# A change to a kernel

A Trainium2 kernel in Tile. Each change is traced through the code before it is run; then its result is given, and at the end why.

## The inputs

From the reference program:

~~~python
D_MODEL = 1024
BATCH = 1
SEQ = 1024
DEPTH = 1
GRID_W = 64
CTX_LEN = 256
N_MIXERS = 2
CONV_WIDTH = 3
GLA_HEADS = 4
GLA_DK_TOT = D_MODEL // 2
GLA_DV_TOT = D_MODEL
GLA_DK = GLA_DK_TOT // GLA_HEADS
GLA_DV = GLA_DV_TOT // GLA_HEADS
GLA_GATE_RANK = 16
GLA_TAU = 16.0
GLA_CHUNK = 64
D_FF = -(-8 * D_MODEL // (3 * 256)) * 256
N_ADA = 6
EPS = 1e-6
kernel_name = "hybrid_conv_gla_diffusion_trunk"
_drawn_inputs = setup_inputs
def setup_inputs(seed: int = 0) -> dict:
    key = jax.random.key(seed)
    ks = jax.random.split(key, 24)
    n_conv = (DEPTH + N_MIXERS - 1) // N_MIXERS
    n_gla = DEPTH // N_MIXERS
    nrm = lambda k, shape, s: jax.random.normal(k, shape, jnp.float32) * s
    d = D_MODEL
    return {
        "x": nrm(ks[0], (BATCH, SEQ, d), 1.0),
        "c": nrm(ks[1], (BATCH, d), 1.0),
        "ctx": nrm(ks[2], (BATCH, CTX_LEN, d), 1.0),
        "c_ctx": nrm(ks[3], (d,), 1.0),
        "ada_w": nrm(ks[4], (DEPTH, d, N_ADA * d), 0.5 * d ** -0.5),
        "ada_b": nrm(ks[5], (DEPTH, N_ADA * d), 0.01),
        "norm1_g": 1.0 + nrm(ks[6], (DEPTH, d), 0.02),
        "norm2_g": 1.0 + nrm(ks[7], (DEPTH, d), 0.02),
        "conv_w_in": nrm(ks[8], (n_conv, d, 3 * d), d ** -0.5),
        "conv_w": nrm(ks[9], (n_conv, CONV_WIDTH, d), CONV_WIDTH ** -0.5),
        "conv_w_out": nrm(ks[10], (n_conv, d, d), d ** -0.5),
        "gla_w_in": nrm(ks[11], (n_gla, d, 2 * GLA_DK_TOT + 2 * GLA_DV_TOT), d ** -0.5),
        "gla_b_r": nrm(ks[12], (n_gla, GLA_DV_TOT), 0.01),
        "gla_w_a1": nrm(ks[13], (n_gla, 2, d, GLA_GATE_RANK), d ** -0.5),
        "gla_w_a2": nrm(ks[14], (n_gla, 2, GLA_GATE_RANK, GLA_DK_TOT), GLA_GATE_RANK ** -0.5),
        "gla_b_a": nrm(ks[15], (n_gla, 2, GLA_DK_TOT), 0.01),
        "gla_norm_g": 1.0 + nrm(ks[16], (n_gla, GLA_DV), 0.02),
        "gla_w_out": nrm(ks[17], (n_gla, GLA_DV_TOT, d), GLA_DV_TOT ** -0.5),
        "ffn_w_in": nrm(ks[18], (DEPTH, d, 2 * D_FF), d ** -0.5),
        "ffn_w_out": nrm(ks[19], (DEPTH, D_FF, d), D_FF ** -0.5),
        "final_g": 1.0 + nrm(ks[20], (d,), 0.02),
    }
def setup_inputs(seed=0):
    import zlib
    import numpy as np
    out = dict(_drawn_inputs(seed))
    spreads = {}
    factors = {'ada_b': 3.418, 'norm1_g': 4.455, 'norm2_g': 34.029, 'final_g': 8.688}
    for name, (base, spread) in spreads.items():
        noise = np.random.default_rng([zlib.crc32(name.encode()), seed]).standard_normal(out[name].shape)
        drawn = base * np.exp(spread * noise) if base else spread * noise
        out[name] = __import__('jax').numpy.asarray(drawn.astype(out[name].dtype))
    for name, factor in factors.items():
        out[name] = (out[name] * factor).astype(out[name].dtype)
    return out
~~~

## The kernel

This version passes the check below.

~~~python
import itertools
from contextlib import ExitStack
import concourse.bass as bass
import concourse.tile as tile
from concourse import mybir
from concourse.masks import make_identity
from concourse._compat import with_exitstack
F32 = mybir.dt.float32
F32R = mybir.dt.float32r
AF = mybir.ActivationFunctionType
ALU = mybir.AluOpType
P = 128
H = 512
GRID_W = 64
EPS = 1e-6
TERMS = ((0, 0), (0, 1), (1, 0))
@with_exitstack
def trunk_kernel(ctx: ExitStack, tc: tile.TileContext, x, c, ada_w, ada_b, norm1_g, norm2_g,
                 conv_w_in, conv_w, conv_w_out, ffn_w_in, ffn_w_out, final_g, out):
    nc = tc.nc
    x, out = x[0], out[0]
    T, D = x.shape
    KD = D // P
    KH = KD // 2
    NT = T // P
    TH = H // P
    FF = ffn_w_out.shape[1]
    NF = FF // P
    FH = NF // 2
    ada_w = ada_w[0]
    conv_w_in, conv_w_out, conv_w = conv_w_in[0], conv_w_out[0], conv_w[0]
    ffn_w_in, ffn_w_out = ffn_w_in[0], ffn_w_out[0]
    cst = ctx.enter_context(tc.tile_pool(name="cst", bufs=1))
    sb = ctx.enter_context(tc.tile_pool(name="sb", bufs=1))
    dram = ctx.enter_context(tc.tile_pool(name="dram", bufs=1, space=bass.MemoryType.DRAM))
    psp = ctx.enter_context(tc.tile_pool(name="psp", bufs=8, space=bass.MemoryType.PSUM))
    def f(ap):
        return ap.bitcast(F32)
    def t_s(name, shape, dt=F32):
        return sb.tile(shape, dt, name=name, tag="s", bufs=32)
    def t_wop(name, shape):
        return sb.tile(shape, F32R, name=name, tag="wop", bufs=8)
    def t_wraw(name, shape):
        return sb.tile(shape, F32, name=name, tag="wraw", bufs=3)
    def t_T(name, shape):
        return sb.tile(shape, F32, name=name, tag="T", bufs=2)
    def t4(name):
        return sb.tile([P, D], F32, name=name, tag="t4", bufs=3)
    def t2(name):
        return sb.tile([P, H], F32, name=name, tag="t2", bufs=6)
    def tiny(name, n=1):
        return sb.tile([P, n], F32, name=name, tag="tiny", bufs=8)
    def bank(name):
        return psp.tile([P, H], F32, name=name, tag="ps")
    def split(hi, lo, raw):
        nc.scalar.copy(hi, raw)
        nc.vector.tensor_tensor(lo, raw, f(hi), op=ALU.subtract)
    def sub(o, a, b):
        nc.vector.tensor_tensor(o, a, b, op=ALU.subtract)
    def add(o, a, b):
        nc.vector.tensor_tensor(o, a, b, op=ALU.add)
    def mul(o, a, b):
        nc.vector.tensor_tensor(o, a, b, op=ALU.mult)
    ident = cst.tile([P, P], F32, name="ident")
    make_identity(nc, ident)
    ones = cst.tile([P, P], F32, name="ones")
    nc.gpsimd.memset(ones, 1.0)
    mhalf = cst.tile([P, 1], F32, name="mhalf")
    nc.gpsimd.memset(mhalf, -0.5)
    rows = t2("rows")[:, :P]
    nc.vector.memset(rows, 0.0)
    R_C, R_G1, R_G2, R_CW, R_AB = 0, KD, 2 * KD, 3 * KD, 6 * KD
    nc.sync.dma_start(rows[R_C:R_C + KD, :], c.rearrange("o (k p) -> (o k) p", p=P))
    nc.sync.dma_start(rows[R_AB:R_AB + 6 * KD, :], ada_b.rearrange("o (k p) -> (o k) p", p=P))
    nc.sync.dma_start(rows[R_G1:R_G1 + KD, :], norm1_g.rearrange("o (k p) -> (o k) p", p=P))
    nc.sync.dma_start(rows[R_G2:R_G2 + KD, :], norm2_g.rearrange("o (k p) -> (o k) p", p=P))
    nc.sync.dma_start(rows[R_CW:R_CW + 3 * KD, :], conv_w.rearrange("t (k p) -> (t k) p", p=P))
    cols_ps = bank("cols_ps")
    nc.tensor.transpose(cols_ps[:, :P], rows, ident)
    cols = cst.tile([P, P], F32, name="cols")
    nc.vector.tensor_copy(cols, cols_ps[:, :P])
    cs = cst.tile([P, KD], F32, name="cs")
    nc.scalar.activation(cs, cols[:, R_C:R_C + KD], AF.Silu)
    ab1 = cst.tile([P, 6 * KD], F32, name="ab1")
    nc.vector.tensor_scalar(ab1, cols[:, R_AB:R_AB + 6 * KD], 1.0, None, op0=ALU.add)
    aw = ada_w.rearrange("(k p) (j d) -> p k j d", p=P, j=6)
    ada_bufs = itertools.cycle([dict(tag="T", bufs=2), dict(tag="t4", bufs=3), dict(tag="t4", bufs=3),
                                dict(tag="T", bufs=2), dict(tag="t4", bufs=3)])
    def ada_sums(j0, nj, d0, w, name):
        acc = sb.tile([P, nj, w], F32, name=f"{name}_acc", tag="t2", bufs=6)
        kk = D // (nj * w)
        for k0 in range(0, KD, kk):
            raw = sb.tile([P, kk, nj, w], F32, name=f"{name}_w{k0}", **next(ada_bufs))
            for j in range(nj):
                nc.sync.dma_start(raw[:, :, j, :], aw[:, k0:k0 + kk, j0 + j, d0:d0 + w])
            for k in range(k0, k0 + kk):
                if k == 0:
                    nc.vector.tensor_scalar(acc, raw[:, 0], cs[:, 0:1], None, op0=ALU.mult)
                else:
                    nc.vector.scalar_tensor_tensor(acc, raw[:, k - k0], cs[:, k:k + 1], acc, op0=ALU.mult, op1=ALU.add)
        return acc
    scale1, shift1, scale2, shift2 = [cst.tile([P, KD], F32, name=n) for n in ("scale1", "shift1", "scale2", "shift2")]
    def ada_columns(acc, j0, d0, w, rg, scale, shift, name):
        for i in range(w // P):
            k = d0 // P + i
            ps = bank(f"{name}_ps{i}")
            nc.tensor.matmul(ps[:, 0:1], lhsT=acc[:, 0, i * P:(i + 1) * P], rhs=ones[:, 0:1], start=True, stop=True)
            nc.tensor.matmul(ps[:, 2:3], lhsT=acc[:, 1, i * P:(i + 1) * P], rhs=ones[:, 0:1], start=True, stop=True)
            nc.vector.tensor_scalar(scale[:, k:k + 1], ps[:, 2:3], ab1[:, (j0 + 1) * KD + k:(j0 + 1) * KD + k + 1],
                                    cols[:, rg + k:rg + k + 1], op0=ALU.add, op1=ALU.mult)
            bcol = R_AB + j0 * KD + k
            nc.vector.tensor_scalar(shift[:, k:k + 1], ps[:, 0:1], cols[:, bcol:bcol + 1], None, op0=ALU.add)
    def ada_row(acc, j, d0, row, name):
        ps = bank(f"{name}_ps")
        nc.tensor.matmul(ps[0:1, :], lhsT=ones[:, 0:1], rhs=acc[:, 0, :], start=True, stop=True)
        b = t2(f"{name}_b")
        nc.sync.dma_start(b[0:1, :], ada_b[0:1, j * D + d0:j * D + d0 + H])
        add(b[0:1, :], ps[0:1, :], b[0:1, :])
        nc.gpsimd.dma_start(row[:, d0:d0 + H], b[0:1, :])
    def rstd_of(sums, name):
        ms = tiny(f"{name}_ms")
        nc.vector.tensor_scalar(ms, sums, 1.0 / D, EPS, op0=ALU.mult, op1=ALU.add)
        r = tiny(f"{name}_r")
        nc.gpsimd.tensor_tensor(r, ms, mhalf, op=ALU.pow)
        return r
    def x_tiles(h):
        xn = []
        for t in range(h * TH, (h + 1) * TH):
            xt = t_s(f"x{t}", [P, D])
            last_load = nc.sync.dma_start(xt, x[t * P:(t + 1) * P, :])
            ss = tiny(f"x{t}_ss")
            xs = t4(f"xs{t}")
            nc.scalar.activation(xs, xt, AF.Square, accum_out=ss)
            r = rstd_of(ss, f"x{t}")
            nc.vector.tensor_scalar(xt, xt, r, None, op0=ALU.mult)
            xn.append(xt)
        return xn, last_load.ins
    def x_transposed(xn, k, h):
        ps = bank(f"xT{h}_{k}")
        for i in range(TH):
            nc.tensor.transpose(ps[:, i * P:(i + 1) * P], xn[i][:, k * P:(k + 1) * P], ident)
        return ps
    C0 = 2
    hT = [[t_s(f"hT{s}{k}", [P, T], F32R) for s in "hl"] for k in range(KD)]
    def modulate1(k, h, src, o):
        nc.scalar.activation(o, src, AF.Identity, scale=scale1[:, k:k + 1], bias=shift1[:, k:k + 1])
        hs = slice(h * H, (h + 1) * H)
        split(hT[k][0][:, hs], hT[k][1][:, hs], o)
    v = [[None, None] for _ in range(KH)]
    def convolve(ct, h, ps):
        hv, u, cv = [t2(f"{n}{ct}_{h}") for n in ("hv", "u", "cv")]
        nc.scalar.copy(hv, ps[0])
        mul(u, ps[1], hv)
        cw = [cols[:, R_CW + t * KD + ct:R_CW + t * KD + ct + 1] for t in range(3)]
        nc.scalar.mul(cv, u, cw[1])
        u3 = u.rearrange("p (r w) -> p r w", w=GRID_W)
        cv3 = cv.rearrange("p (r w) -> p r w", w=GRID_W)
        nc.vector.scalar_tensor_tensor(cv3[:, :, 1:], u3[:, :, :-1], cw[0], cv3[:, :, 1:], op0=ALU.mult, op1=ALU.add)
        nc.vector.scalar_tensor_tensor(cv3[:, :, :-1], u3[:, :, 1:], cw[2], cv3[:, :, :-1], op0=ALU.mult, op1=ALU.add)
        if ct % 2 == 0:
            v[ct // 2][h] = t_s(f"v{ct}_{h}", [P, 2, H])
        mul(v[ct // 2][h][:, ct % 2, :], ps[2], cv)
    def weights0(k):
        raw = t_wraw(f"w0r_{k}", [P, 3, C0 * P])
        nc.sync.dma_start(raw, conv_w_in[k * P:(k + 1) * P, :].rearrange("p (j n) -> p j n", j=3)[:, :, :C0 * P])
        w = [t_s(f"w0{s}_{k}", [P, 3, C0 * P], F32R) if k % 2 else t_wop(f"w0{s}_{k}", [P, 3, C0 * P]) for s in "hl"]
        split(*w, raw)
        return w
    def weights1(ct, j):
        c0 = j * D + ct * P
        raw = t_wraw(f"w1r_{ct}_{j}", [P, KD, P])
        last = nc.sync.dma_start(raw, conv_w_in[:, c0:c0 + P].rearrange("(k p) n -> p k n", p=P)).ins
        w = [t_wop(f"w1{s}_{ct}_{j}", [P, KD, P]) for s in "hl"]
        split(*w, raw)
        return w, last
    xn, _ = x_tiles(0)
    xT0 = [t_s(f"xT0_{k}", [P, 2, H]) for k in range(KH)]
    for k in range(KD):
        ps = x_transposed(xn, k, 0)
        nc.scalar.copy(xT0[k // 2][:, k % 2, :], ps)
    JS = (2, 1, 0)
    ps0 = {}
    w0 = []
    def term0(k, h):
        for ct in range(C0):
            for j in JS:
                if k == 0:
                    ps0[ct, j, h] = bank(f"u{ct}_{j}_{h}")
                for i, (wi, hi) in enumerate(TERMS):
                    nc.tensor.matmul(ps0[ct, j, h], lhsT=w0[k][wi][:, j, ct * P:(ct + 1) * P],
                                     rhs=hT[k][hi][:, h * H:(h + 1) * H],
                                     start=(k == 0 and i == 0), stop=(k == KD - 1 and i == 2))
    chunks = [(0, 1), (1, 1), (2, 2), (4, 2), (6, 2)]
    def columns1(k, n):
        acc = ada_sums(0, 2, k * P, n * P, f"ada_{k}")
        ada_columns(acc, 0, k * P, n * P, R_G1, scale1, shift1, f"ada_{k}")
    for k, n in chunks[:2]:
        columns1(k, n)
    for k in range(KD):
        w0.append(weights0(k))
        modulate1(k, 0, xT0[k // 2][:, k % 2, :], xT0[k // 2][:, k % 2, :])
        term0(k, 0)
        if k % 2 == 0 and k + 2 < KD:
            columns1(k + 2, 2)
    xn, last = x_tiles(1)
    for ct in range(C0):
        convolve(ct, 0, [ps0[ct, j, 0] for j in JS])
    for k in range(KD):
        ps = x_transposed(xn, k, 1)
        modulate1(k, 1, ps, t2(f"h1_{k}"))
    for k in range(KD):
        term0(k, 1)
    for ct in range(C0):
        convolve(ct, 1, [ps0[ct, j, 1] for j in JS])
    rows2 = [dram.tile([1, D], F32, name=f"g{n}_row") for n in (1, 2)]
    pending = []
    extra = [(2, 0), (2, 1), (3, 0), (3, 1), (3, 2), (3, 3), (5, 0), (5, 1)]
    per = {2: 2, 3: 1, 4: 1, 5: 2, 6: 1, 7: 1}
    def ada_finish():
        for acc, j, n in pending:
            if j == 3:
                ada_columns(acc, 3, n * 2 * P, 2 * P, R_G2, scale2, shift2, f"ada2_{n}")
            else:
                ada_row(acc, j, n * H, rows2[j == 5], f"g{j}_{n}")
        pending.clear()
    for ct in range(C0, KD):
        ws = []
        for j in JS:
            w, last = weights1(ct, j)
            ws.append(w)
        ps = [[bank(f"u{ct}_{j}_{h}") for h in range(2)] for j in JS]
        for j in range(3):
            for k in range(KD):
                for i, (wi, hi) in enumerate(TERMS):
                    for h in range(2):
                        mm = nc.tensor.matmul(ps[j][h], lhsT=ws[j][wi][:, k, :], rhs=hT[k][hi][:, h * H:(h + 1) * H],
                                              start=(k == 0 and i == 0), stop=(k == KD - 1 and i == 2))
        with tc.issue_after(mm.ins):
            ada_finish()
        for h in range(2):
            convolve(ct, h, [ps[j][h] for j in range(3)])
        for _ in range(per[ct]):
            j, n = extra.pop(0)
            with tc.issue_after(last):
                if j == 3:
                    acc = ada_sums(3, 2, n * 2 * P, 2 * P, f"ada2_{n}")
                else:
                    acc = ada_sums(j, 1, n * H, H, f"g{j}_{n}")
            pending.append((acc, j, n))
    wo = []
    for k in range(KD):
        raw = t_wraw(f"wor_{k}", [P, D])
        nc.sync.dma_start(raw, conv_w_out[k * P:(k + 1) * P, :])
        wo.append([t_s(f"wo{s}_{k}", [P, D], F32R) for s in "hl"])
        split(*wo[k], raw)
    g1 = t_T("g1", [P, D])
    nc.gpsimd.dma_start(g1, rows2[0].broadcast_to([P, D]))
    x1d = dram.tile([T, D], F32, name="x1d")
    h2 = [[None, None] for _ in range(KH)]
    A = {}
    def operand(name, kp, raw):
        A[name, kp] = [t_s(f"A{name}{s}{kp}", [P, 2, H], F32R) for s in "hl"]
        split(*A[name, kp], raw)
    def h2_of(t, xn):
        h, ts = t // TH, slice((t % TH) * P, (t % TH + 1) * P)
        for g in range(2):
            ps2 = bank(f"x1T{t}_{g}")
            for i in range(4):
                k = 4 * g + i
                nc.tensor.transpose(ps2[:, i * P:(i + 1) * P], xn[:, k * P:(k + 1) * P], ident)
            for i in range(4):
                k = 4 * g + i
                if t % TH == 0 and k % 2 == 0:
                    h2[k // 2][h] = t_s(f"h2_{k}_{h}", [P, 2, H])
                nc.vector.tensor_scalar(h2[k // 2][h][:, k % 2, ts], ps2[:, i * P:(i + 1) * P],
                                        scale2[:, k:k + 1], shift2[:, k:k + 1], op0=ALU.mult, op1=ALU.add)
    def v_tile(t):
        h, ts = t // TH, slice((t % TH) * P, (t % TH + 1) * P)
        vt = [t_wop(f"v{s}_t{t}", [P, KD, P]) for s in "hl"]
        for kp in range(KH):
            split(vt[0][:, 2 * kp:2 * kp + 2, :], vt[1][:, 2 * kp:2 * kp + 2, :], v[kp][h][:, :, ts])
        return vt
    vt = v_tile(0)
    xn = None
    for t in range(NT):
        vn = v_tile(t + 1) if t + 1 < NT else None
        xt = t4(f"xr{t}")
        nc.sync.dma_start(xt, x[t * P:(t + 1) * P, :])
        ys = [bank(f"y{t}_{n}") for n in range(2)]
        for k in range(KD):
            for n in range(2):
                for i, (vi, wi) in enumerate(TERMS):
                    mm = nc.tensor.matmul(ys[n], lhsT=vt[vi][:, k, :], rhs=wo[k][wi][:, n * H:(n + 1) * H],
                                          start=(k == 0 and i == 0), stop=(k == KD - 1 and i == 2))
        with tc.issue_after(mm.ins):
            if t == 0:
                ada_finish()
            else:
                h2_of(t - 1, xn)
        x1 = t4(f"x1_{t}")
        for n in range(2):
            ns = slice(n * H, (n + 1) * H)
            mul(x1[:, ns], ys[n], g1[:, ns])
            add(x1[:, ns], x1[:, ns], xt[:, ns])
        nc.gpsimd.dma_start(x1d[t * P:(t + 1) * P, :], x1)
        ss = tiny(f"x1_{t}_ss")
        xn = xt
        nc.scalar.activation(xn, x1, AF.Square, accum_out=ss)
        r = rstd_of(ss, f"x1_{t}")
        nc.scalar.mul(xn, x1, r)
        vt = vn
        if t == TH + 1:
            for kp in range(2):
                operand("11", kp, h2[kp][0])
    for kp in range(2):
        operand("12", kp, h2[kp + 2][0])
    def of(pair, which):
        return lambda wi, k: pair[wi][:, KH * which + k, :]
    class Pair:
        def __init__(self, ft):
            self.ft = ft
            self.raw = []
            for j in range(2):
                raw = t_wraw(f"w2r_{ft}_{j}", [P, KD, P])
                nc.sync.dma_start(raw, ffn_w_in[:, j * FF + ft * P:j * FF + (ft + 1) * P].rearrange("(k p) n -> p k n", p=P))
                self.raw.append(raw)
            self.wb = self.pair("b", self.raw[0])
            self.pa, self.pb, self.pc = [bank(f"p{n}_{ft}") for n in "abc"]
            self.w, self.started = {"P1": of(self.wb, 0), "P2": of(self.wb, 1)}, set()
        def pair(self, name, raw):
            w = [t_wop(f"B{name}{s}_{self.ft}", [P, KD, P]) for s in "hl"]
            split(*w, raw)
            return w
        def weights(self):
            b11, b21 = self.raw[0][:, :KH, :], self.raw[0][:, KH:, :]
            b12, b22 = self.raw[1][:, :KH, :], self.raw[1][:, KH:, :]
            ta, tb = [t_T(f"T{n}_{self.ft}", [P, 2, KH, P]) for n in "ab"]
            sub(ta[:, 0], b12, b11)
            sub(tb[:, 0], b22, ta[:, 0])
            sub(tb[:, 1], b21, tb[:, 0])
            wtb = self.pair("tb", tb.rearrange("p a k n -> p (a k) n"))
            sub(ta[:, 1], b22, b12)
            wta = self.pair("ta", ta.rearrange("p a k n -> p (a k) n"))
            w22 = t_wop(f"B22_{self.ft}", [P, 2, KH, P])
            split(w22[:, 0], w22[:, 1], b22)
            self.w |= {"P6": of(wtb, 0), "P4": of(wtb, 1), "P5": of(wta, 0), "P7": of(wta, 1),
                       "P3": lambda wi, k: w22[:, wi, k, :]}
        PLAN = {"P1": ("pa", "11", 0), "P2": ("pa", "12", 1), "P5": ("pc", "S1", 0), "P3": ("pc", "S4", 1),
                "P6": ("pb", "S2", 0), "P7": ("pb", "S3", 0), "P4": ("pb", "22", 1)}
        def product(self, name):
            into, aname, last = self.PLAN[name]
            ps, w = getattr(self, into), self.w[name]
            first = into not in self.started
            self.started.add(into)
            for kp in range(2):
                for kk in range(2):
                    for i, (wi, hi) in enumerate(TERMS):
                        nc.tensor.matmul(ps, lhsT=w(wi, 2 * kp + kk), rhs=A[aname, kp][hi][:, kk, :],
                                         start=(first and kp == 0 and kk == 0 and i == 0),
                                         stop=(kp == 1 and kk == 1 and i == 2),
                                         skip_group_check=not first)
            getattr(self, "after" + name)()
        def afterP1(self):
            self.e = t4(f"e_{self.ft}")
            nc.scalar.copy(self.e[:, :H], self.pa)
        def afterP2(self):
            self.sa = t2(f"sa_{self.ft}")
            nc.scalar.activation(self.sa, self.pa, AF.Silu)
        def afterP6(self):
            self.q = t2(f"q_{self.ft}")
            add(self.q, self.pb, self.e[:, :H])
        def afterP7(self):
            self.r = t2(f"r_{self.ft}")
            add(self.r, self.pb, self.e[:, :H])
            if "pc" in self.started:
                add(self.r, self.pc, self.r)
        def afterP5(self):
            if hasattr(self, "r"):
                add(self.r, self.pc, self.r)
        def afterP4(self):
            self.sc = t2(f"sc_{self.ft}")
            add(self.sc, self.pb, self.e[:, :H])
            nc.scalar.activation(self.sc, self.sc, AF.Silu)
        def afterP3(self):
            global akeep
            ft, up = self.ft, self.e[:, H:]
            add(up, self.pc, self.q)
            at = self.at = t_s(f"a_{ft}", [P, 2, H])
            mul(at[:, 1, :], self.r, self.sc)
            mul(at[:, 0, :], up, self.sa)
    ad = {n: dram.tile([FH, P, H], F32, name=f"ad_{n}") for n in ("11", "12", "22", "S1", "S2", "S3", "S4")}
    def spill(i, first, second):
        a, at = first.at, second.at
        nc.gpsimd.dma_start(ad["12"][i], at[:, 0, :])
        nc.gpsimd.dma_start(ad["22"][i], at[:, 1, :])
        sx, sy = t_s(f"asx_{i}", [P, 2, H]), t_s(f"asy_{i}", [P, 2, H])
        add(sx[:, 0, :], a[:, 1, :], at[:, 1, :])
        sub(sx[:, 1, :], sx[:, 0, :], a[:, 0, :])
        sub(sy[:, 0, :], a[:, 0, :], a[:, 1, :])
        sub(sy[:, 1, :], at[:, 0, :], sx[:, 1, :])
        nc.gpsimd.dma_start(ad["S1"][i], sx[:, 0, :])
        nc.gpsimd.dma_start(ad["S2"][i], sx[:, 1, :])
        nc.gpsimd.dma_start(ad["S3"][i], sy[:, 0, :])
        nc.gpsimd.dma_start(ad["S4"][i], sy[:, 1, :])
    two = [Pair(0), Pair(FH)]
    for name in ("P1", "P2"):
        two[0].product(name)
    h2_of(NT - 1, xn)
    for name in ("P1", "P2"):
        two[1].product(name)
    s1 = [t4(f"S1_{kp}").rearrange("p (k t) -> p k t", k=2) for kp in range(2)]
    two[0].weights()
    for kp in range(2):
        add(s1[kp], h2[kp][1], h2[kp + 2][1])
        operand("S1", kp, s1[kp])
    two[0].product("P5")
    two[1].weights()
    two[1].product("P5")
    for kp in range(2):
        sub(h2[kp][1], h2[kp][0], h2[kp][1])
        sub(h2[kp][0], s1[kp], h2[kp][0])
        operand("S2", kp, h2[kp][0])
    for p in two:
        p.product("P6")
    for kp in range(2):
        operand("S3", kp, h2[kp][1])
    for p in two:
        p.product("P7")
    for kp in range(2):
        operand("22", kp, h2[kp + 2][1])
    for p in two:
        p.product("P4")
    for kp in range(2):
        sub(h2[kp + 2][0], h2[kp + 2][0], h2[kp][0])
        operand("S4", kp, h2[kp + 2][0])
    for p in two:
        p.product("P3")
    nc.gpsimd.dma_start(ad["11"][0], two[0].at[:, 0, :])
    spill(0, *two)
    for i in range(1, FH):
        two = []
        for ft in (i, i + FH):
            p = Pair(ft)
            p.weights()
            for name in ("P1", "P6", "P2", "P7", "P5", "P4", "P3"):
                p.product(name)
            two.append(p)
            if ft == i:
                nc.gpsimd.dma_start(ad["11"][i], p.at[:, 0, :])
        spill(i, *two)
    ksteps = [(k, min(2, FH - k)) for k in range(0, FH, 2)]
    wq = {"11": (0, 0), "12": (0, 1), "21": (1, 0), "22": (1, 1)}
    def quarter(o, name, k, n):
        kh, nh = wq[name]
        r0 = (kh * FH + k) * P
        nc.sync.dma_start(o, ffn_w_out[r0:r0 + n * P, nh * H:(nh + 1) * H].rearrange("(k p) n -> p k n", p=P))
    tchain = {}
    def wsource(pname, k, n):
        def load(name, where=t_wraw):
            o = where(f"w3_{pname}_{name}_{k}", [P, 2, H])
            quarter(o[:, :n], name, k, n)
            return o[:, :n]
        if pname == "P1":
            return load("11")
        if pname == "P2":
            return load("21")
        if pname == "P3":
            return load("22")
        if pname == "P5":
            tchain[k] = load("12", t_s)
            sub(tchain[k], tchain[k], load("11"))
        elif pname == "P6":
            sub(tchain[k], load("22"), tchain[k])
        elif pname == "P4":
            sub(tchain[k], load("21"), tchain[k])
        else:
            o = load("22")
            sub(o, o, load("12"))
            return o
        return tchain[k]
    top, bot = [None] * TH, [None] * TH
    def finish(t, z):
        x1 = t4(f"x1r_{t}") if t >= TH else t_s(f"x1r_{t}", [P, D])
        nc.sync.dma_start(x1, x1d[t * P:(t + 1) * P, :])
        mul(z, z, g2)
        add(z, z, x1)
        s = tiny(f"z{t}_ss")
        nc.scalar.activation(x1, z, AF.Square, accum_out=s)
        r = rstd_of(s, f"z{t}")
        nc.vector.scalar_tensor_tensor(x1, z, r, fg, op0=ALU.mult, op1=ALU.mult)
        nc.sync.dma_start(out[t * P:(t + 1) * P, :], x1)
    L, R = slice(0, H), slice(H, D)
    def epilogue(pname, t, z):
        if pname == "P1":
            top[t] = t_s(f"top{t}", [P, D])
            nc.scalar.copy(top[t][:, L], z)
        elif pname == "P5":
            bot[t] = t_s(f"bot{t}", [P, D])
            nc.scalar.copy(bot[t][:, R], z)
        elif pname == "P6":
            add(top[t][:, R], z, top[t][:, L])
        elif pname == "P7":
            add(bot[t][:, L], z, top[t][:, R])
            add(top[t][:, R], top[t][:, R], bot[t][:, R])
            add(bot[t][:, R], bot[t][:, L], bot[t][:, R])
        elif pname == "P4":
            add(bot[t][:, L], z, bot[t][:, L])
            finish(t + TH, bot[t])
        elif pname == "P2":
            add(top[t][:, L], z, top[t][:, L])
        else:
            add(top[t][:, R], z, top[t][:, R])
            finish(t, top[t])
    done = None
    for pname, aname in (("P1", "11"), ("P5", "S1"), ("P6", "S2"), ("P7", "S3"), ("P4", "22"), ("P2", "12"), ("P3", "S4")):
        zs = [bank(f"z{pname}_{t}") for t in range(TH)]
        ops = []
        for k, n in ksteps:
            araw = t_s(f"a3_{pname}_{k}", [P, 2, H])
            last = nc.sync.dma_start(araw[:, :n], ad[aname][k:k + n].rearrange("k p t -> p k t")).ins
            ah, al = [t_s(f"a3{s}_{pname}_{k}", [P, 2, H], F32R) for s in "hl"]
            split(ah[:, :n], al[:, :n], araw[:, :n])
            wr = wsource(pname, k, n)
            wt = t_wop if pname != "P3" or k < 8 else (lambda name, shape: t_s(name, shape, F32R))
            wh, wl = [wt(f"w3{s}_{pname}_{k}", [P, 2, H]) for s in "hl"]
            split(wh[:, :n], wl[:, :n], wr)
            ops.append(((ah, al), (wh, wl)))
            if k == 2 and done:
                for t in range(TH):
                    with tc.issue_after(last):
                        epilogue(done[0], t, done[1][t])
            if pname == "P7" and k == 4:
                g2, fg = t_s("g2", [P, D]), t_s("fg", [P, D])
                with tc.issue_after(last):
                    nc.sync.dma_start(g2, rows2[1].broadcast_to([P, D]))
                    nc.sync.dma_start(fg, final_g.rearrange("(o d) -> o d", o=1).broadcast_to([P, D]))
        def steps(t, k):
            a, w = ops[k // 2]
            for i, (ai, wi) in enumerate(TERMS):
                nc.tensor.matmul(zs[t], lhsT=a[ai][:, k % 2, t * P:(t + 1) * P], rhs=w[wi][:, k % 2, :],
                                 start=(k == 0 and i == 0), stop=(k == FH - 1 and i == 2))
        if pname == "P3":
            for t in range(TH):
                for k in range(FH):
                    steps(t, k)
                epilogue(pname, t, zs[t])
        else:
            for k in range(FH):
                for t in range(TH):
                    steps(t, k)
        done = (pname, zs)
_INS = ["x", "c", "ada_w", "ada_b", "norm1_g", "norm2_g", "conv_w_in", "conv_w", "conv_w_out",
        "ffn_w_in", "ffn_w_out", "final_g"]
_OUTS = [((1, 1024, 1024), "float32")]
def kernel(**inputs):
    import numpy as _np
    import concourse.bacc as _bacc
    import concourse.tile as _tile
    from concourse import mybir as _mybir
    from concourse.bass_utils import run_bass_kernel_spmd as _run
    nc = _bacc.Bacc("TRN2", target_bir_lowering=False, num_devices=1)
    arrays, args = {}, []
    for name in _INS:
        a = _np.ascontiguousarray(inputs[name])
        arrays[f"in_{name}_dram"] = a
        args.append(nc.dram_tensor(f"in_{name}_dram", a.shape, _mybir.dt.from_np(a.dtype), kind="ExternalInput").ap())
    for i, (shape, dtype) in enumerate(_OUTS):
        dt = _mybir.dt.from_np(_np.dtype(dtype))
        args.append(nc.dram_tensor(f"out_{i}_dram", shape, dt, kind="ExternalOutput").ap())
    with _tile.TileContext(nc) as tc:
        trunk_kernel(tc, *args)
    r = _run(nc, [arrays], core_ids=[0])
    got = tuple(r.results[0][f"out_{i}_dram"] for i in range(len(_OUTS)))
    return got[0]
~~~

## The check

Each version is built for the chip and then run in the instruction-level simulator with its race detector on. The run must end, and the outputs must be finite and agree with the reference within bounds. A version can fail by a data race, a semaphore race, a deadlock, NaN or inf, wrong values, a read of memory that it has not written, or a refusal by the build. The simulator fills memory that was never written with NaN and refuses most reads of bytes that still belong to an earlier tile. Tile gives a tile its slot at its first write; tiles of one tag take their slots in the order in which the code first writes them, while other ready work may be reordered; a deadlock over slots is found when the kernel is built.

## Change 1, to the kernel above

~~~diff
--- before.py
+++ after.py
@@ -1,5 +1,5 @@
 import itertools
-from contextlib import ExitStack
+from contextlib import ExitStack, nullcontext
 import concourse.bass as bass
 import concourse.tile as tile
 from concourse import mybir
@@ -41,11 +41,9 @@
     def t_wop(name, shape):
         return sb.tile(shape, F32R, name=name, tag="wop", bufs=8)
     def t_wraw(name, shape):
-        return sb.tile(shape, F32, name=name, tag="wraw", bufs=3)
-    def t_T(name, shape):
-        return sb.tile(shape, F32, name=name, tag="T", bufs=2)
-    def t4(name):
-        return sb.tile([P, D], F32, name=name, tag="t4", bufs=3)
+        return sb.tile(shape, F32, name=name, tag="wraw", bufs=5)
+    def t4(name, shape=None):
+        return sb.tile(shape or [P, D], F32, name=name, tag="t4", bufs=3)
     def t2(name):
         return sb.tile([P, H], F32, name=name, tag="t2", bufs=6)
     def tiny(name, n=1):
@@ -63,7 +61,7 @@
         nc.vector.tensor_tensor(o, a, b, op=ALU.mult)
     ident = cst.tile([P, P], F32, name="ident")
     make_identity(nc, ident)
-    ones = cst.tile([P, P], F32, name="ones")
+    ones = cst.tile([P, 1], F32, name="ones")
     nc.gpsimd.memset(ones, 1.0)
     mhalf = cst.tile([P, 1], F32, name="mhalf")
     nc.gpsimd.memset(mhalf, -0.5)
@@ -84,13 +82,12 @@
     ab1 = cst.tile([P, 6 * KD], F32, name="ab1")
     nc.vector.tensor_scalar(ab1, cols[:, R_AB:R_AB + 6 * KD], 1.0, None, op0=ALU.add)
     aw = ada_w.rearrange("(k p) (j d) -> p k j d", p=P, j=6)
-    ada_bufs = itertools.cycle([dict(tag="T", bufs=2), dict(tag="t4", bufs=3), dict(tag="t4", bufs=3),
-                                dict(tag="T", bufs=2), dict(tag="t4", bufs=3)])
+    ada_bufs = itertools.cycle([t_wraw, t4, t4, t_wraw, t4])
     def ada_sums(j0, nj, d0, w, name):
         acc = sb.tile([P, nj, w], F32, name=f"{name}_acc", tag="t2", bufs=6)
         kk = D // (nj * w)
         for k0 in range(0, KD, kk):
-            raw = sb.tile([P, kk, nj, w], F32, name=f"{name}_w{k0}", **next(ada_bufs))
+            raw = next(ada_bufs)(f"{name}_w{k0}", [P, kk, nj, w])
             for j in range(nj):
                 nc.sync.dma_start(raw[:, :, j, :], aw[:, k0:k0 + kk, j0 + j, d0:d0 + w])
             for k in range(k0, k0 + kk):
@@ -187,9 +184,10 @@
                 if k == 0:
                     ps0[ct, j, h] = bank(f"u{ct}_{j}_{h}")
                 for i, (wi, hi) in enumerate(TERMS):
-                    nc.tensor.matmul(ps0[ct, j, h], lhsT=w0[k][wi][:, j, ct * P:(ct + 1) * P],
-                                     rhs=hT[k][hi][:, h * H:(h + 1) * H],
-                                     start=(k == 0 and i == 0), stop=(k == KD - 1 and i == 2))
+                    mm = nc.tensor.matmul(ps0[ct, j, h], lhsT=w0[k][wi][:, j, ct * P:(ct + 1) * P],
+                                          rhs=hT[k][hi][:, h * H:(h + 1) * H],
+                                          start=(k == 0 and i == 0), stop=(k == KD - 1 and i == 2))
+        return mm
     chunks = [(0, 1), (1, 1), (2, 2), (4, 2), (6, 2)]
     def columns1(k, n):
         acc = ada_sums(0, 2, k * P, n * P, f"ada_{k}")
@@ -199,15 +197,17 @@
     for k in range(KD):
         w0.append(weights0(k))
         modulate1(k, 0, xT0[k // 2][:, k % 2, :], xT0[k // 2][:, k % 2, :])
-        term0(k, 0)
+        mm = term0(k, 0)
         if k % 2 == 0 and k + 2 < KD:
             columns1(k + 2, 2)
-    xn, last = x_tiles(1)
+        if k == 4:
+            xn, last = x_tiles(1)
     for ct in range(C0):
         convolve(ct, 0, [ps0[ct, j, 0] for j in JS])
-    for k in range(KD):
-        ps = x_transposed(xn, k, 1)
-        modulate1(k, 1, ps, t2(f"h1_{k}"))
+    with tc.issue_after(mm.ins):
+        for k in range(KD):
+            ps = x_transposed(xn, k, 1)
+            modulate1(k, 1, ps, t2(f"h1_{k}"))
     for k in range(KD):
         term0(k, 1)
     for ct in range(C0):
@@ -253,7 +253,7 @@
         nc.sync.dma_start(raw, conv_w_out[k * P:(k + 1) * P, :])
         wo.append([t_s(f"wo{s}_{k}", [P, D], F32R) for s in "hl"])
         split(*wo[k], raw)
-    g1 = t_T("g1", [P, D])
+    g1 = t_wraw("g1", [P, D])
     nc.gpsimd.dma_start(g1, rows2[0].broadcast_to([P, D]))
     x1d = dram.tile([T, D], F32, name="x1d")
     h2 = [[None, None] for _ in range(KH)]
@@ -272,8 +272,11 @@
                 k = 4 * g + i
                 if t % TH == 0 and k % 2 == 0:
                     h2[k // 2][h] = t_s(f"h2_{k}_{h}", [P, 2, H])
-                nc.vector.tensor_scalar(h2[k // 2][h][:, k % 2, ts], ps2[:, i * P:(i + 1) * P],
-                                        scale2[:, k:k + 1], shift2[:, k:k + 1], op0=ALU.mult, op1=ALU.add)
+                o, src = h2[k // 2][h][:, k % 2, ts], ps2[:, i * P:(i + 1) * P]
+                if i % 2:
+                    nc.scalar.activation(o, src, AF.Identity, scale=scale2[:, k:k + 1], bias=shift2[:, k:k + 1])
+                else:
+                    nc.vector.tensor_scalar(o, src, scale2[:, k:k + 1], shift2[:, k:k + 1], op0=ALU.mult, op1=ALU.add)
     def v_tile(t):
         h, ts = t // TH, slice((t % TH) * P, (t % TH + 1) * P)
         vt = [t_wop(f"v{s}_t{t}", [P, KD, P]) for s in "hl"]
@@ -287,26 +290,32 @@
         xt = t4(f"xr{t}")
         nc.sync.dma_start(xt, x[t * P:(t + 1) * P, :])
         ys = [bank(f"y{t}_{n}") for n in range(2)]
-        for k in range(KD):
-            for n in range(2):
-                for i, (vi, wi) in enumerate(TERMS):
-                    mm = nc.tensor.matmul(ys[n], lhsT=vt[vi][:, k, :], rhs=wo[k][wi][:, n * H:(n + 1) * H],
-                                          start=(k == 0 and i == 0), stop=(k == KD - 1 and i == 2))
-        with tc.issue_after(mm.ins):
-            if t == 0:
-                ada_finish()
-            else:
-                h2_of(t - 1, xn)
+        steps = [(k, n) for k in range(KD) for n in range(2)]
+        for at, (k, n) in enumerate(steps):
+            for i, (vi, wi) in enumerate(TERMS):
+                mm = nc.tensor.matmul(ys[n], lhsT=vt[vi][:, k, :], rhs=wo[k][wi][:, n * H:(n + 1) * H],
+                                      start=(k == 0 and i == 0), stop=(k == KD - 1 and i == 2))
+            if at == 9:
+                with tc.issue_after(mm.ins):
+                    if t == 0:
+                        ada_finish()
+                    else:
+                        h2_of(t - 1, xn)
         x1 = t4(f"x1_{t}")
+        ss = [tiny(f"x1_{t}_ss{n}") for n in range(2)]
+        xn = xt
         for n in range(2):
             ns = slice(n * H, (n + 1) * H)
             mul(x1[:, ns], ys[n], g1[:, ns])
             add(x1[:, ns], x1[:, ns], xt[:, ns])
+            if t == NT - 1:
+                nc.scalar.activation(xn[:, ns], x1[:, ns], AF.Square, accum_out=ss[n])
+        if t == NT - 1:
+            add(ss[0], ss[0], ss[1])
+        else:
+            nc.scalar.activation(xn, x1, AF.Square, accum_out=ss[0])
         nc.gpsimd.dma_start(x1d[t * P:(t + 1) * P, :], x1)
-        ss = tiny(f"x1_{t}_ss")
-        xn = xt
-        nc.scalar.activation(xn, x1, AF.Square, accum_out=ss)
-        r = rstd_of(ss, f"x1_{t}")
+        r = rstd_of(ss[0], f"x1_{t}")
         nc.scalar.mul(xn, x1, r)
         vt = vn
         if t == TH + 1:
@@ -327,23 +336,20 @@
             self.wb = self.pair("b", self.raw[0])
             self.pa, self.pb, self.pc = [bank(f"p{n}_{ft}") for n in "abc"]
             self.w, self.started = {"P1": of(self.wb, 0), "P2": of(self.wb, 1)}, set()
-        def pair(self, name, raw):
-            w = [t_wop(f"B{name}{s}_{self.ft}", [P, KD, P]) for s in "hl"]
+        def pair(self, name, raw, tile=t_wop):
+            w = [tile(f"B{name}{s}_{self.ft}", [P, KD, P]) for s in "hl"]
             split(*w, raw)
             return w
-        def weights(self):
-            b11, b21 = self.raw[0][:, :KH, :], self.raw[0][:, KH:, :]
-            b12, b22 = self.raw[1][:, :KH, :], self.raw[1][:, KH:, :]
-            ta, tb = [t_T(f"T{n}_{self.ft}", [P, 2, KH, P]) for n in "ab"]
-            sub(ta[:, 0], b12, b11)
-            sub(tb[:, 0], b22, ta[:, 0])
-            sub(tb[:, 1], b21, tb[:, 0])
-            wtb = self.pair("tb", tb.rearrange("p a k n -> p (a k) n"))
-            sub(ta[:, 1], b22, b12)
-            wta = self.pair("ta", ta.rearrange("p a k n -> p (a k) n"))
+        def weights(self, tile=t_wop):
+            (b11, b21), (b12, b22) = [(raw[:, :KH, :], raw[:, KH:, :]) for raw in self.raw]
             w22 = t_wop(f"B22_{self.ft}", [P, 2, KH, P])
             split(w22[:, 0], w22[:, 1], b22)
-            self.w |= {"P6": of(wtb, 0), "P4": of(wtb, 1), "P5": of(wta, 0), "P7": of(wta, 1),
+            sub(b11, b12, b11)
+            sub(b12, b22, b12)
+            sub(b22, b22, b11)
+            sub(b21, b21, b22)
+            w0, w1 = self.pair("t0", self.raw[0], tile), self.pair("t1", self.raw[1], tile)
+            self.w |= {"P5": of(w0, 0), "P4": of(w0, 1), "P7": of(w1, 0), "P6": of(w1, 1),
                        "P3": lambda wi, k: w22[:, wi, k, :]}
         PLAN = {"P1": ("pa", "11", 0), "P2": ("pa", "12", 1), "P5": ("pc", "S1", 0), "P3": ("pc", "S4", 1),
                 "P6": ("pb", "S2", 0), "P7": ("pb", "S3", 0), "P4": ("pb", "22", 1)}
@@ -382,7 +388,6 @@
             add(self.sc, self.pb, self.e[:, :H])
             nc.scalar.activation(self.sc, self.sc, AF.Silu)
         def afterP3(self):
-            global akeep
             ft, up = self.ft, self.e[:, H:]
             add(up, self.pc, self.q)
             at = self.at = t_s(f"a_{ft}", [P, 2, H])
@@ -403,19 +408,21 @@
         nc.gpsimd.dma_start(ad["S3"][i], sy[:, 0, :])
         nc.gpsimd.dma_start(ad["S4"][i], sy[:, 1, :])
     two = [Pair(0), Pair(FH)]
-    for name in ("P1", "P2"):
-        two[0].product(name)
+    for p in two:
+        p.weights(lambda name, shape: t_s(name, shape, F32R))
+    three = two + [Pair(1)]
+    two[0].product("P1")
+    two[1].product("P1")
     h2_of(NT - 1, xn)
-    for name in ("P1", "P2"):
-        two[1].product(name)
-    s1 = [t4(f"S1_{kp}").rearrange("p (k t) -> p k t", k=2) for kp in range(2)]
-    two[0].weights()
+    three[2].product("P1")
+    for p in three:
+        p.product("P2")
+    s1 = [t_wraw(f"S1_{kp}", [P, 2, H]) for kp in range(2)]
     for kp in range(2):
         add(s1[kp], h2[kp][1], h2[kp + 2][1])
         operand("S1", kp, s1[kp])
-    two[0].product("P5")
-    two[1].weights()
-    two[1].product("P5")
+    for p in two:
+        p.product("P5")
     for kp in range(2):
         sub(h2[kp][1], h2[kp][0], h2[kp][1])
         sub(h2[kp][0], s1[kp], h2[kp][0])
@@ -440,55 +447,83 @@
     for i in range(1, FH):
         two = []
         for ft in (i, i + FH):
-            p = Pair(ft)
+            p = three[2] if ft == 1 else Pair(ft)
             p.weights()
             for name in ("P1", "P6", "P2", "P7", "P5", "P4", "P3"):
-                p.product(name)
+                if ft != 1 or name not in ("P1", "P2"):
+                    p.product(name)
             two.append(p)
             if ft == i:
                 nc.gpsimd.dma_start(ad["11"][i], p.at[:, 0, :])
         spill(i, *two)
+    queued = []
+    def load(o, src):
+        with tc.issue_after(queued[-1]) if queued else nullcontext():
+            queued.append(nc.sync.dma_start(o, src).ins)
     ksteps = [(k, min(2, FH - k)) for k in range(0, FH, 2)]
     wq = {"11": (0, 0), "12": (0, 1), "21": (1, 0), "22": (1, 1)}
     def quarter(o, name, k, n):
         kh, nh = wq[name]
         r0 = (kh * FH + k) * P
-        nc.sync.dma_start(o, ffn_w_out[r0:r0 + n * P, nh * H:(nh + 1) * H].rearrange("(k p) n -> p k n", p=P))
+        load(o, ffn_w_out[r0:r0 + n * P, nh * H:(nh + 1) * H].rearrange("(k p) n -> p k n", p=P))
     tchain = {}
     def wsource(pname, k, n):
-        def load(name, where=t_wraw):
+        def part(name, where=t_wraw):
             o = where(f"w3_{pname}_{name}_{k}", [P, 2, H])
             quarter(o[:, :n], name, k, n)
             return o[:, :n]
         if pname == "P1":
-            return load("11")
+            return part("11")
         if pname == "P2":
-            return load("21")
+            return part("21")
         if pname == "P3":
-            return load("22")
+            return part("22")
         if pname == "P5":
-            tchain[k] = load("12", t_s)
-            sub(tchain[k], tchain[k], load("11"))
+            tchain[k] = part("12", t_s)
+            sub(tchain[k], tchain[k], part("11"))
         elif pname == "P6":
-            sub(tchain[k], load("22"), tchain[k])
+            sub(tchain[k], part("22"), tchain[k])
         elif pname == "P4":
-            sub(tchain[k], load("21"), tchain[k])
+            sub(tchain[k], part("21"), tchain[k])
         else:
-            o = load("22")
-            sub(o, o, load("12"))
+            o = part("22")
+            sub(o, o, part("12"))
             return o
         return tchain[k]
     top, bot = [None] * TH, [None] * TH
     def finish(t, z):
-        x1 = t4(f"x1r_{t}") if t >= TH else t_s(f"x1r_{t}", [P, D])
-        nc.sync.dma_start(x1, x1d[t * P:(t + 1) * P, :])
+        x1 = t_s(f"x1r_{t}", [P, D])
+        load(x1, x1d[t * P:(t + 1) * P, :])
         mul(z, z, g2)
         add(z, z, x1)
         s = tiny(f"z{t}_ss")
         nc.scalar.activation(x1, z, AF.Square, accum_out=s)
         r = rstd_of(s, f"z{t}")
         nc.vector.scalar_tensor_tensor(x1, z, r, fg, op0=ALU.mult, op1=ALU.mult)
-        nc.sync.dma_start(out[t * P:(t + 1) * P, :], x1)
+        nc.scalar.dma_start(out[t * P:(t + 1) * P, :], x1)
+    ssl = {}
+    def before(t):
+        z = top[t]
+        x1 = t_s(f"x1r_{t}", [P, D])
+        load(x1, x1d[t * P:(t + 1) * P, :])
+        mul(z, z, g2)
+        add(z, z, x1)
+        ssl[t] = tiny(f"z{t}_ssl")
+        nc.scalar.activation(x1[:, L], z[:, L], AF.Square, accum_out=ssl[t])
+        mul(z[:, L], z[:, L], fg[:, L])
+    def after(t, ps):
+        z = top[t]
+        p = t2(f"zr{t}")
+        mul(p, ps, g2[:, R])
+        add(z[:, R], z[:, R], p)
+        s = tiny(f"z{t}_ss")
+        nc.scalar.activation(p, z[:, R], AF.Square, accum_out=s)
+        add(s, s, ssl[t])
+        r = rstd_of(s, f"z{t}")
+        nc.vector.scalar_tensor_tensor(z[:, R], z[:, R], r, fg[:, R], op0=ALU.mult, op1=ALU.mult)
+        nc.scalar.mul(z[:, L], z[:, L], r)
+        nc.sync.dma_start(out[t * P:(t + 1) * P, R], z[:, R])
+        nc.scalar.dma_start(out[t * P:(t + 1) * P, L], z[:, L])
     L, R = slice(0, H), slice(H, D)
     def epilogue(pname, t, z):
         if pname == "P1":
@@ -508,32 +543,34 @@
             finish(t + TH, bot[t])
         elif pname == "P2":
             add(top[t][:, L], z, top[t][:, L])
+            before(t)
         else:
-            add(top[t][:, R], z, top[t][:, R])
-            finish(t, top[t])
+            after(t, z)
     done = None
     for pname, aname in (("P1", "11"), ("P5", "S1"), ("P6", "S2"), ("P7", "S3"), ("P4", "22"), ("P2", "12"), ("P3", "S4")):
         zs = [bank(f"z{pname}_{t}") for t in range(TH)]
-        ops = []
-        for k, n in ksteps:
-            araw = t_s(f"a3_{pname}_{k}", [P, 2, H])
-            last = nc.sync.dma_start(araw[:, :n], ad[aname][k:k + n].rearrange("k p t -> p k t")).ins
-            ah, al = [t_s(f"a3{s}_{pname}_{k}", [P, 2, H], F32R) for s in "hl"]
-            split(ah[:, :n], al[:, :n], araw[:, :n])
+        ops, early = [], {}
+        def weights3(k, n):
             wr = wsource(pname, k, n)
             wt = t_wop if pname != "P3" or k < 8 else (lambda name, shape: t_s(name, shape, F32R))
             wh, wl = [wt(f"w3{s}_{pname}_{k}", [P, 2, H]) for s in "hl"]
             split(wh[:, :n], wl[:, :n], wr)
-            ops.append(((ah, al), (wh, wl)))
+            return wh, wl
+        if pname == "P1":
+            early = {k: weights3(k, n) for k, n in ksteps[:2]}
+        for k, n in ksteps:
+            araw = t_s(f"a3_{pname}_{k}", [P, 2, H])
+            load(araw[:, :n], ad[aname][k:k + n].rearrange("k p t -> p k t"))
+            ah, al = [t_s(f"a3{s}_{pname}_{k}", [P, 2, H], F32R) for s in "hl"]
+            split(ah[:, :n], al[:, :n], araw[:, :n])
+            ops.append(((ah, al), early.get(k) or weights3(k, n)))
             if k == 2 and done:
                 for t in range(TH):
-                    with tc.issue_after(last):
-                        epilogue(done[0], t, done[1][t])
+                    epilogue(done[0], t, done[1][t])
             if pname == "P7" and k == 4:
                 g2, fg = t_s("g2", [P, D]), t_s("fg", [P, D])
-                with tc.issue_after(last):
-                    nc.sync.dma_start(g2, rows2[1].broadcast_to([P, D]))
-                    nc.sync.dma_start(fg, final_g.rearrange("(o d) -> o d", o=1).broadcast_to([P, D]))
+                load(g2, rows2[1].broadcast_to([P, D]))
+                load(fg, final_g.rearrange("(o d) -> o d", o=1).broadcast_to([P, D]))
         def steps(t, k):
             a, w = ops[k // 2]
             for i, (ai, wi) in enumerate(TERMS):
~~~

### Trace

1. Hunks in order.
- Import of `nullcontext`. Tag `T` (2×4 KiB) goes, `wraw` grows from 3 to 5 slots, and `t4` takes a shape.
- `ones` becomes [P,1]. `ada_bufs` cycles over `t_wraw` and `t4`.
- `term0` returns `mm`. `x_tiles(1)` moves into the loop at k=4, and the second half's transposes go under `issue_after`.
- `g1` moves to `wraw`. `h2_of` splits its work between ScalarE and VectorE.
- The y loop calls the deferred work at step 9. The last tile's square sum is taken in halves.
- `weights()` works in place in the raw tiles. The first two Pairs put four tiles each into tag `s`. Pair(1) is started early, and `S1` moves to `wraw`.
- Phase 3 gets chained loads, `before`/`after`, and early weights.

2. Space. `s` 32×4, `wop` 8×4, `wraw` 5×4, `t4` 3×4 and `t2` 6×2 KiB give 128+32+20+12+12 = 204 KiB. Before it was 128+32+12+8+12+12 = 204 KiB. `ones` shrinks, so the sum does not grow.

3. Does any use of `ones` need more than one column? `ada_columns` uses `rhs=ones[:, 0:1]` and `ada_row` uses `lhsT=ones[:, 0:1]`. Both fit in [P,1].

4. Ada raw tiles. Chunk (0,1) has nj=2, w=128, kk=4: 4·2·128·4 = 4096 B. Chunk (2,2) has kk=2 and again 4096 B. Both fit `wraw` and `t4`.

5. Phase 1 slots of `s`. x0..3 and xT0 take 8; k=0..4 add 2, 4, 2, 4, 2 for 22; x4..7 make 26; k=5 and 6 bring 32. k=7 needs four more, and x0..3 are free once `x_transposed(xn, k, 0)` has run. The `issue_after(mm.ins)` edge binds only the PE transposes, and they stand behind that matmul in the code anyway.

6. Is the in-place algebra right? The old forms are P5 = b12−b11, P7 = b22−b12, P6 = b22−P5, P4 = b21−P6. In the new code `sub(b11, b12, b11)` is P5 in raw0 half 0, and `sub(b12, b22, b12)` is P7 in raw1 half 0. `sub(b22, b22, b11)` is P6 in raw1 half 1, and `sub(b21, b21, b22)` is P4 in raw0 half 1. The map `of(w0,0)`, `of(w0,1)`, `of(w1,0)`, `of(w1,1)` agrees, and `w22` is split before b22 changes.

7. `wraw` around the Pairs: g1 and four w2r tiles fill 5. The w2r tiles of Pair(0) and Pair(FH) end with `weights()`, which stands before Pair(1). Then w2r_1 ×2 and S1 ×2 fit. `wop`: Bb 2+2, B22 1+1, Bb_1 2 = 8, which also fits.

8. Tag `s` during the y loop: wo 16, v 8, h2 first half 4 make 28. v's first half ends with `v_tile(3)`, h2's second half takes its place, and A11 reaches 32. A12 takes the four slots of v's second half. When the y matmuls end, wo frees 16, leaving h2 8, A11 4, A12 4 = 16.

9. Now the new lines `p.weights(lambda name, shape: t_s(name, shape, F32R))` for two Pairs. Each calls `self.pair` twice with two tiles, so 8 in all: 24 held. `operand("S1", kp, ...)` adds 4 for 28, and `operand("S2", ...)` adds 4 for 32. `operand("S3", ...)` wants 4 more. What can be freed before that?

10. Holders one by one.
- A11, A12, S1, S2 (16 tiles) are read by `product` for every ft up to 21, so they stay.
- Bt0 of both Pairs (4) holds P5 and P4; P4 reads A["22"], which follows S3 in tag order.
- Bt1 of both Pairs (4) holds P7 and P6; P7 reads A["S3"] itself.
- h2[2..3][1] are the source of `operand("22", ...)`, after S3.
- h2[0..1][1] are the source of `operand("S3", ...)`.
- h2[2..3][0] are the source of S4.
- h2[0..1][0] have their last read in `sub(h2[kp + 2][0], h2[kp + 2][0], h2[kp][0])`.

11. Step 10 in code order shows 32 held and none free, but ready work may be reordered, so this alone does not decide. The same caution is needed for `t2` in the earlier code: sa, q, r, sc for two Pairs are 8 tiles in 6 slots. That resolves there because P3 may run early and `add(up, self.pc, self.q)` frees q before sc is written.

12. Apply that freedom to `s`. The S4 subtraction writes in place and needs no slot. Its inputs are ready once A12 and S2 are split, so it can run early and free h2[0][0] and h2[1][0]: 30 held. S3_0 hi and lo bring 32. Its split ends h2[0][1]: 31. S3_1 hi brings 32. S3_1 lo now needs a slot, while h2[1][1] is released only after `nc.vector.tensor_tensor(lo, raw, f(hi))`, the very write that waits. Three slots were freed for four tiles.

13. Is there another source? P7 needs both kp of S3, so Bt1 stays. P4 needs "22", whose tiles come later in the tag. `at`, `sx` and `sy` are not yet written. Outside PSUM, Pair(1) holds only `wop`, `wraw`, `t4` and `t2` tiles. So the best order is one slot short. Before the change, without the 8 Bt tiles, S3 reached only 28 and "22" 32 at most.

14. The remaining places, briefly. `t2` with sa_1 added has 9 tiles in 6 slots: q_0 freed by an early P3 gives r_FH, q_FH gives sc_0, and then the first Pair's tiles give sc_FH; it could resolve if `s` did. PSUM: three `pa` banks, with `pc` and `pb` following after `pa` is read. In phase 3, `before` writes `ssl` and scales the left half by fg, and `after` adds both sums before applying r; the algebra agrees with `finish`.

15. Weighing. Arithmetic, space and operand legality hold. The slot cycle in tag `s` at the second S3 operand stands on every schedule, since even the most favourable reordering leaves it one slot short. The forecast is a deadlock over slots found when the kernel is built.

Verdict before the run: it deadlocks (chance of passing: 8 in 100).

### Result

The version deadlocked.

~~~text
DeadlockException: Deadlock detected!
Tile AS3l1_3261 (needed by I-3263, InstTensorTensor from kernel.py::55) is waiting for a slot of tag 's' of pool 'sb' (bufs=32); all of that tag's slots are held by A11h0_2812, A11h1_2816, A11l0_2813, A11l1_2817, A12h0_3000, A12h1_3004, A12l0_3001, A12l1_3005, AS1h0_3183, AS1h1_3188, AS1l0_3184, AS1l1_3189, AS2h0_3218, AS2h1_3224, AS2l0_3219, AS2l1_3225, AS3h0_3256, AS3h1_3260, AS3l0_3257, Bt0h_0_3044, Bt0h_11_3059, Bt0l_0_3045, Bt0l_11_3060, Bt1h_0_3048, Bt1h_11_3063, Bt1l_0_3049, Bt1l_11_3064, h2_2_1_2766, h2_4_0_2394, h2_4_1_2774, h2_6_0_2397, h2_6_1_2777.
Tile Bbl_12_3480 (needed by I-3482, InstTensorTensor from kernel.py::55) is waiting for a slot of tag 'wop' of pool 'sb' (bufs=8); all of that tag's slots are held by B22_0_3037, B22_11_3052, B22_1_3387, Bbh_12_3479, Bt0h_1_3394, Bt0l_1_3395, Bt1h_1_3398, Bt1l_1_3399.
Tile w2r_13_1_3742 (needed by I-3743, InstDMACopy from kernel.py::334) is waiting for a slot of tag 'wraw' of pool 'sb' (bufs=5); all of that tag's slots are held by w2r_12_0_3475, w2r_12_1_3477, w2r_13_0_3740, w2r_2_0_3613, w2r_2_1_3615.
If the tiles on a line above must be live at the same time, raise bufs= for their tag or give some of them another tag.
  line 607, in kernel: with _tile.TileContext(nc) as tc:
~~~

## Why change 1 failed

Another version passed the same check. Against the failing version (the hunks that bear on the fault; 4 others are left out):

~~~diff
--- before.py
+++ after.py
@@ -323,45 +323,42 @@
                 operand("11", kp, h2[kp][0])
     for kp in range(2):
         operand("12", kp, h2[kp + 2][0])
-    def of(pair, which):
-        return lambda wi, k: pair[wi][:, KH * which + k, :]
     class Pair:
         def __init__(self, ft):
-            self.ft = ft
+            self.ft, self.w, self.started = ft, {}, set()
             self.raw = []
             for j in range(2):
                 raw = t_wraw(f"w2r_{ft}_{j}", [P, KD, P])
                 nc.sync.dma_start(raw, ffn_w_in[:, j * FF + ft * P:j * FF + (ft + 1) * P].rearrange("(k p) n -> p k n", p=P))
                 self.raw.append(raw)
-            self.wb = self.pair("b", self.raw[0])
+            self.weight("P1", self.raw[0][:, :KH, :])
+            self.weight("P2", self.raw[0][:, KH:, :])
             self.pa, self.pb, self.pc = [bank(f"p{n}_{ft}") for n in "abc"]
-            self.w, self.started = {"P1": of(self.wb, 0), "P2": of(self.wb, 1)}, set()
-        def pair(self, name, raw, tile=t_wop):
-            w = [tile(f"B{name}{s}_{self.ft}", [P, KD, P]) for s in "hl"]
-            split(*w, raw)
-            return w
+        def weight(self, name, raw, tile=t_wop):
+            w = self.w[name] = tile(f"B{name}_{self.ft}", [P, 2, KH, P])
+            split(w[:, 0], w[:, 1], raw)
         def weights(self, tile=t_wop):
             (b11, b21), (b12, b22) = [(raw[:, :KH, :], raw[:, KH:, :]) for raw in self.raw]
-            w22 = t_wop(f"B22_{self.ft}", [P, 2, KH, P])
-            split(w22[:, 0], w22[:, 1], b22)
+            self.weight("P3", b22)
             sub(b11, b12, b11)
+            self.weight("P5", b11, tile)
             sub(b12, b22, b12)
             sub(b22, b22, b11)
+            self.weight("P6", b22, tile)
+            self.weight("P7", b12, tile)
             sub(b21, b21, b22)
-            w0, w1 = self.pair("t0", self.raw[0], tile), self.pair("t1", self.raw[1], tile)
-            self.w |= {"P5": of(w0, 0), "P4": of(w0, 1), "P7": of(w1, 0), "P6": of(w1, 1),
-                       "P3": lambda wi, k: w22[:, wi, k, :]}
-        PLAN = {"P1": ("pa", "11", 0), "P2": ("pa", "12", 1), "P5": ("pc", "S1", 0), "P3": ("pc", "S4", 1),
-                "P6": ("pb", "S2", 0), "P7": ("pb", "S3", 0), "P4": ("pb", "22", 1)}
+            self.weight("P4", b21, tile)
+        PLAN = {"P1": ("pa", "11"), "P2": ("pa", "12"), "P5": ("pc", "S1"), "P3": ("pc", "S4"),
+                "P6": ("pb", "S2"), "P7": ("pb", "S3"), "P4": ("pb", "22")}
         def product(self, name):
-            into, aname, last = self.PLAN[name]
+            into, aname = self.PLAN[name]
             ps, w = getattr(self, into), self.w[name]
             first = into not in self.started
             self.started.add(into)
             for kp in range(2):
                 for kk in range(2):
                     for i, (wi, hi) in enumerate(TERMS):
-                        nc.tensor.matmul(ps, lhsT=w(wi, 2 * kp + kk), rhs=A[aname, kp][hi][:, kk, :],
+                        nc.tensor.matmul(ps, lhsT=w[:, wi, 2 * kp + kk, :], rhs=A[aname, kp][hi][:, kk, :],
                                          start=(first and kp == 0 and kk == 0 and i == 0),
                                          stop=(kp == 1 and kk == 1 and i == 2),
                                          skip_group_check=not first)
~~~

Tag `s` has 32 slots. `p.weights(lambda name, shape: t_s(name, shape, F32R))` puts eight tiles there for `Pair(0)` and `Pair(FH)`. The message lists A11, A12, AS1 and AS2 (16), three AS3 tiles, eight Bt tiles and five h2 tiles: 32, with `AS3l1` waiting.

`AS3l1` is written by `split`'s subtraction, which reads `h2_2_1`, so that slot cannot come free first. The Bt tiles cannot either. Each pairs two products: `Bt0` holds P5 and P4, `Bt1` holds P7 and P6. P7 reads `A["S3"]`, which is incomplete, and P4 reads `A["22"]`, whose tiles come later in the tag. Finishing P5 and P6 therefore releases nothing. The S4 subtraction ran early and freed two h2 tiles and S3's first split freed a third: three slots for four tiles.

The `wop` and `wraw` lines likely follow from this: `B22_0` and `B22_11` wait for P3, which needs S4.

The repair's `weight` gives each product its own `[P, 2, KH, P]` tile, also 4096 B. The slot count stays eight, but P5's two tiles and P6's two tiles end with those products, before S3, and free four slots. That is a cure. The deciding rule, slots given at first write in code order within a tag, is from the check's text; the holders are from the message.

On a chip. The build stops while the instructions are being ordered, so no program exists and nothing reaches a chip.

The trace in hindsight. Steps 9 to 13 decided it: 16 + 8 + 4 + 4 = 32 held, then the most favourable reordering, three slots freed for four tiles. The message shows exactly that state, with `h2_0_0`, `h2_2_0` and `h2_0_1` gone and `h2_2_1` held. Step 14 left `t2` open, nine tiles in six slots, "could resolve if `s` did"; the message names no `t2` tile, but the printed hunks of the passing version do not show whether it keeps the early `Pair(1)` P2, so that point stays open. The phase 3 algebra of `before` and `after` was not run in the failing version, and the printed hunks of the passing version do not show these functions, so this result does not test that part of the trace.

To carry over. When a change moves tiles into a nearly full tag, list for each held tile the last reader of every part packed in it, then count slots under the most favourable reordering. A tile shared by an early and a late product stays until the late one.
